# Low part of the last sample's cached V pages split between GpSimd and VectorE, with a second completion semaphore

A Trainium2 kernel in raw Bass, reviewed for correctness before it was run.

## The reference

~~~python
import math
import jax, jax.numpy as jnp
from jax import lax
import numpy as np
D_MODEL = 1024
BATCH = 1
SEQ = 256
DEPTH = 2
DEC_BATCH = 8
DEC_SEQ = 8
PAST_LEN = 2048
PAGE_SIZE = 128
HEAD_DIM = 128
DN_HEADS = 4
MOBA_HEADS = 4
DN_WIDTH = DN_HEADS * HEAD_DIM
MOBA_WIDTH = MOBA_HEADS * HEAD_DIM
MIX_WIDTH = DN_WIDTH + MOBA_WIDTH
DN_CONV = 4
DN_CHUNK = 64
MOBA_BLOCK = 256
MOBA_TOPK = 3
MOBA_QCHUNK = 32
SC_CONV = 3
FFN_CONV = 3
D_FF = 2816
N_ATT_LAYERS = (DEPTH + 1) // 2
N_CONV_LAYERS = DEPTH // 2
OFF_DN_QKV = 0
OFF_DN_Z = 3 * DN_WIDTH
OFF_DN_BETA = OFF_DN_Z + DN_WIDTH
OFF_DN_A = OFF_DN_BETA + DN_HEADS
OFF_MB_QKV = OFF_DN_A + DN_HEADS
IN_MIX_WIDTH = OFF_MB_QKV + 3 * MOBA_WIDTH
DEEPNORM_ALPHA = (2.0 * DEPTH) ** 0.25
DEEPNORM_BETA = (8.0 * DEPTH) ** -0.25
LN_EPS = 1e-5
NORM_EPS = 1e-6
NEG_INF = -1e30
kernel_name = "hybrid_gdn_moba_shortconv_step"
def layer_norm(x, g, b):
    xf = x.astype(jnp.float32)
    mu = jnp.mean(xf, -1, keepdims=True)
    var = jnp.mean(jnp.square(xf - mu), -1, keepdims=True)
    return ((xf - mu) * lax.rsqrt(var + LN_EPS) * g.astype(jnp.float32) + b.astype(jnp.float32)).astype(x.dtype)
def rms_norm(x):
    xf = x.astype(jnp.float32)
    return xf * lax.rsqrt(jnp.mean(jnp.square(xf), -1, keepdims=True) + NORM_EPS)
def l2_norm(x):
    xf = x.astype(jnp.float32)
    return xf * lax.rsqrt(jnp.sum(jnp.square(xf), -1, keepdims=True) + NORM_EPS)
def causal_dwconv(x, w, buf):
    width = w.shape[0]
    t = x.shape[1]
    xp = jnp.concatenate([buf.astype(x.dtype), x], axis=1)
    y = xp[:, 0:t] * w[0]
    for i in range(1, width):
        y = y + xp[:, i:i + t] * w[i]
    return y, xp[:, t:]
def gated_delta_rule(q, k, v, g, beta, s0):
    bsz, t, h, _ = q.shape
    c = min(DN_CHUNK, t)
    n = -(-t // c)
    pad = n * c - t
    def chunks(a):
        a = jnp.pad(a, ((0, 0), (0, pad)) + ((0, 0),) * (a.ndim - 2))
        a = a.reshape((bsz, n, c) + a.shape[2:])
        return jnp.moveaxis(a, (1, 3), (0, 2))
    qc, kc, vc, gc, bc = (chunks(a) for a in (q, k, v, g, beta))
    incl = jnp.tril(jnp.ones((c, c), bool))
    strict = jnp.tril(jnp.ones((c, c), bool), -1)
    eye = jnp.eye(c, dtype=jnp.float32)
    def step(s, inp):
        qi, ki, vi, gi, bi = inp
        gcum = jnp.cumsum(gi, -1)
        diff = gcum[..., :, None] - gcum[..., None, :]
        decay = jnp.where(incl, jnp.exp(jnp.where(incl, diff, 0.0)), 0.0)
        kb = ki * bi[..., None]
        lower = jnp.where(strict, jnp.einsum('bhid,bhjd->bhij', kb, ki) * decay, 0.0)
        tmat = lax.linalg.triangular_solve(eye + lower, jnp.broadcast_to(eye, lower.shape),
                                           left_side=True, lower=True, unit_diagonal=True)
        u = tmat @ (vi * bi[..., None])
        w = tmat @ (kb * jnp.exp(gcum)[..., None])
        v_new = u - w @ s
        intra = jnp.einsum('bhid,bhjd->bhij', qi, ki) * decay
        out = (qi * jnp.exp(gcum)[..., None]) @ s + intra @ v_new
        g_last = gcum[..., -1:]
        s = s * jnp.exp(g_last)[..., None] + jnp.einsum('bhcd,bhce->bhde', ki * jnp.exp(g_last - gcum)[..., None], v_new)
        return s, out
    s, out = lax.scan(step, s0, (qc, kc, vc, gc, bc))
    out = jnp.moveaxis(out, (0, 2), (1, 3)).reshape(bsz, n * c, h, -1)[:, :t]
    return out, s
def moba_attend(q, k_all, v_all, pos0):
    bsz, t, h, dh = q.shape
    length = k_all.shape[1]
    nb = -(-length // MOBA_BLOCK)
    pad = nb * MOBA_BLOCK - length
    kp = jnp.pad(k_all, ((0, 0), (0, pad), (0, 0), (0, 0)))
    vp = jnp.pad(v_all, ((0, 0), (0, pad), (0, 0), (0, 0)))
    kb = jnp.moveaxis(kp.reshape(bsz, nb, MOBA_BLOCK, h, dh), 3, 1)
    vb = jnp.moveaxis(vp.reshape(bsz, nb, MOBA_BLOCK, h, dh), 3, 1)
    k_mean = jnp.mean(kb.astype(jnp.float32), axis=3)
    qh = jnp.moveaxis(q, 2, 1)
    q_pos = pos0 + jnp.arange(t)
    own = q_pos // MOBA_BLOCK
    gate = jnp.einsum('bhtd,bhnd->bhtn', qh.astype(jnp.float32), k_mean)
    gate = jnp.where(jnp.arange(nb)[None, :] < own[:, None], gate, NEG_INF)
    n_sel = min(MOBA_TOPK, nb)
    _, sel = lax.top_k(gate, n_sel)
    sel_ok = jnp.arange(n_sel)[None, :] < own[:, None]
    blocks = jnp.concatenate([sel.astype(jnp.int32),
                              jnp.broadcast_to(own.astype(jnp.int32)[None, None, :, None], (bsz, h, t, 1))], -1)
    ok = jnp.concatenate([sel_ok, jnp.ones((t, 1), bool)], -1)
    r = n_sel + 1
    qc = math.gcd(t, MOBA_QCHUNK)
    nq = t // qc
    qs = jnp.moveaxis(qh.reshape(bsz, h, nq, qc, dh), 2, 0)
    bs = jnp.moveaxis(blocks.reshape(bsz, h, nq, qc, r), 2, 0)
    ps = q_pos.reshape(nq, qc)
    oks = ok.reshape(nq, qc, r)
    kflat = kb.reshape(bsz, h, nb, MOBA_BLOCK * dh)
    vflat = vb.reshape(bsz, h, nb, MOBA_BLOCK * dh)
    slopes = jnp.asarray(2.0 ** (-8.0 * np.arange(1, h + 1) / h), jnp.float32)
    scale = dh ** -0.5
    def attend(args):
        qi, bi, pi, oki = args
        idx = bi.reshape(bsz, h, qc * r, 1)
        kg = jnp.take_along_axis(kflat, idx, axis=2).reshape(bsz, h, qc, r, MOBA_BLOCK, dh)
        vg = jnp.take_along_axis(vflat, idx, axis=2).reshape(bsz, h, qc, r, MOBA_BLOCK, dh)
        s_pos = bi[..., None] * MOBA_BLOCK + jnp.arange(MOBA_BLOCK)
        dist = pi[:, None, None] - s_pos
        allowed = oki[:, :, None] & (dist >= 0)
        logits = (jnp.einsum('bhqd,bhqrsd->bhqrs', qi.astype(jnp.float32), kg.astype(jnp.float32)) * scale
                  - slopes[:, None, None, None] * dist.astype(jnp.float32))
        logits = jnp.where(allowed, logits, NEG_INF)
        p = jax.nn.softmax(logits.reshape(bsz, h, qc, r * MOBA_BLOCK), axis=-1).reshape(logits.shape)
        return jnp.einsum('bhqrs,bhqrsd->bhqd', p, vg.astype(jnp.float32)).astype(q.dtype)
    out = lax.map(attend, (qs, bs, ps, oks))
    out = jnp.moveaxis(out, 0, 2).reshape(bsz, h, t, dh)
    return jnp.moveaxis(out, 1, 2).reshape(bsz, t, h * dh)
def mix_even(x, pos0, past_kv, s0, conv0, w_in, conv_w, a_log, dt_bias, norm_w, w_out):
    bsz, t, _ = x.shape
    hcat = x @ w_in
    dn_qkv = hcat[..., OFF_DN_QKV:OFF_DN_Z]
    dn_z = hcat[..., OFF_DN_Z:OFF_DN_BETA]
    dn_b = hcat[..., OFF_DN_BETA:OFF_DN_A]
    dn_a = hcat[..., OFF_DN_A:OFF_MB_QKV]
    mb_qkv = hcat[..., OFF_MB_QKV:].reshape(bsz, t, 3, MOBA_HEADS, HEAD_DIM)
    qkv, conv_new = causal_dwconv(dn_qkv, conv_w, conv0)
    qkv = jax.nn.silu(qkv).reshape(bsz, t, 3, DN_HEADS, HEAD_DIM)
    q = l2_norm(qkv[:, :, 0]) * HEAD_DIM ** -0.5
    k = l2_norm(qkv[:, :, 1])
    v = qkv[:, :, 2].astype(jnp.float32)
    beta = jax.nn.sigmoid(dn_b.astype(jnp.float32))
    g = -jnp.exp(a_log.astype(jnp.float32)) * jax.nn.softplus(dn_a.astype(jnp.float32) + dt_bias.astype(jnp.float32))
    o_dn, s = gated_delta_rule(q, k, v, g, beta, s0.astype(jnp.float32))
    o_dn = rms_norm(o_dn) * norm_w.astype(jnp.float32) * jax.nn.silu(dn_z.reshape(bsz, t, DN_HEADS, HEAD_DIM).astype(jnp.float32))
    o_dn = o_dn.reshape(bsz, t, DN_WIDTH).astype(x.dtype)
    mq, mk, mv = mb_qkv[:, :, 0], mb_qkv[:, :, 1], mb_qkv[:, :, 2]
    if past_kv is None:
        k_all, v_all = mk, mv
    else:
        k_all = jnp.concatenate([past_kv[0].astype(mk.dtype), mk], axis=1)
        v_all = jnp.concatenate([past_kv[1].astype(mv.dtype), mv], axis=1)
    o_mb = moba_attend(mq, k_all, v_all, pos0)
    y = jnp.concatenate([o_dn, o_mb], axis=-1) @ w_out
    return y, s.astype(x.dtype), conv_new, mk, mv
def shortconv_mix(x, w_in, conv_w, buf, w_out):
    gate_b, gate_c, xh = jnp.split(x @ w_in, 3, axis=-1)
    u, buf_new = causal_dwconv(gate_c * xh, conv_w, buf)
    return (gate_b * u) @ w_out, buf_new
def conv_ffn(x, w_up, conv_w, buf, w_down):
    u, gt = jnp.split(x @ w_up, 2, axis=-1)
    uc, buf_new = causal_dwconv(u, conv_w, buf)
    return (jax.nn.gelu(uc, approximate=False) * gt) @ w_down, buf_new
def trunk(x, pos0, past_kv, dn_s0, dn_c0, sc_c0, ffn_c0, w_in_mix, dn_conv_w, dn_a_log, dn_dt_bias, dn_norm_w,
          w_out_mix, w_in_sc, sc_conv_w, w_out_sc, ln_mix_g, ln_mix_b, w_up, ffn_conv_w, w_down, ln_ffn_g, ln_ffn_b):
    ks, vs, dns, dncs, sccs, ffcs = [], [], [], [], [], []
    for layer in range(DEPTH):
        i = layer // 2
        if layer % 2 == 0:
            y, s, dnc, k_new, v_new = mix_even(x, pos0, past_kv(i), dn_s0[i], dn_c0[i], w_in_mix[i], dn_conv_w[i],
                                               dn_a_log[i], dn_dt_bias[i], dn_norm_w[i], w_out_mix[i])
            ks.append(k_new)
            vs.append(v_new)
            dns.append(s)
            dncs.append(dnc)
        else:
            y, scc = shortconv_mix(x, w_in_sc[i], sc_conv_w[i], sc_c0[i], w_out_sc[i])
            sccs.append(scc)
        x = layer_norm(DEEPNORM_ALPHA * x + y, ln_mix_g[layer], ln_mix_b[layer])
        y, ffc = conv_ffn(x, w_up[layer], ffn_conv_w[layer], ffn_c0[layer], w_down[layer])
        ffcs.append(ffc)
        x = layer_norm(DEEPNORM_ALPHA * x + y, ln_ffn_g[layer], ln_ffn_b[layer])
    return x, jnp.stack(ks), jnp.stack(vs), jnp.stack(dns), jnp.stack(dncs), jnp.stack(sccs), jnp.stack(ffcs)
def setup_inputs(seed: int = 0) -> dict:
    key = jax.random.key(seed)
    keys = iter(jax.random.split(key, 32))
    def nrm(shape, scale=1.0):
        return jax.random.normal(next(keys), shape, jnp.float32) * scale
    n_pages = PAST_LEN // PAGE_SIZE
    n_used = DEC_BATCH * n_pages
    n_pool = n_used + max(1, n_used // 4)
    kv_shape = (N_ATT_LAYERS, n_pool, PAGE_SIZE, MOBA_HEADS, HEAD_DIM)
    page_table = jax.random.permutation(next(keys), n_pool)[:n_used].reshape(DEC_BATCH, n_pages).astype(jnp.int32)
    dt = jnp.exp(jax.random.uniform(next(keys), (N_ATT_LAYERS, DN_HEADS), jnp.float32, math.log(1e-3), math.log(1e-1)))
    return {
        "x_prompt": nrm((BATCH, SEQ, D_MODEL)),
        "x_sample": nrm((DEC_BATCH, DEC_SEQ, D_MODEL)),
        "cache_k": nrm(kv_shape),
        "cache_v": nrm(kv_shape),
        "state_dn": nrm((N_ATT_LAYERS, DEC_BATCH, DN_HEADS, HEAD_DIM, HEAD_DIM), 0.1),
        "state_dn_conv": nrm((N_ATT_LAYERS, DEC_BATCH, DN_CONV - 1, 3 * DN_WIDTH)),
        "state_sc_conv": nrm((N_CONV_LAYERS, DEC_BATCH, SC_CONV - 1, D_MODEL)),
        "state_ffn_conv": nrm((DEPTH, DEC_BATCH, FFN_CONV - 1, D_FF)),
        "page_table": page_table,
        "w_in_mix": nrm((N_ATT_LAYERS, D_MODEL, IN_MIX_WIDTH), D_MODEL ** -0.5),
        "dn_conv_w": nrm((N_ATT_LAYERS, DN_CONV, 3 * DN_WIDTH), DN_CONV ** -0.5),
        "dn_a_log": jnp.log(jax.random.uniform(next(keys), (N_ATT_LAYERS, DN_HEADS), jnp.float32, 1.0, 16.0)),
        "dn_dt_bias": dt + jnp.log(-jnp.expm1(-dt)),
        "dn_norm_w": 1.0 + nrm((N_ATT_LAYERS, HEAD_DIM), 0.02),
        "w_out_mix": nrm((N_ATT_LAYERS, MIX_WIDTH, D_MODEL), DEEPNORM_BETA * MIX_WIDTH ** -0.5),
        "w_in_sc": nrm((N_CONV_LAYERS, D_MODEL, 3 * D_MODEL), D_MODEL ** -0.5),
        "sc_conv_w": nrm((N_CONV_LAYERS, SC_CONV, D_MODEL), SC_CONV ** -0.5),
        "w_out_sc": nrm((N_CONV_LAYERS, D_MODEL, D_MODEL), DEEPNORM_BETA * D_MODEL ** -0.5),
        "ln_mix_g": 1.0 + nrm((DEPTH, D_MODEL), 0.02),
        "ln_mix_b": nrm((DEPTH, D_MODEL), 0.02),
        "w_up": nrm((DEPTH, D_MODEL, 2 * D_FF), D_MODEL ** -0.5),
        "ffn_conv_w": nrm((DEPTH, FFN_CONV, D_FF), FFN_CONV ** -0.5),
        "w_down": nrm((DEPTH, D_FF, D_MODEL), DEEPNORM_BETA * D_FF ** -0.5),
        "ln_ffn_g": 1.0 + nrm((DEPTH, D_MODEL), 0.02),
        "ln_ffn_b": nrm((DEPTH, D_MODEL), 0.02),
    }
def reference(x_prompt, x_sample, cache_k, cache_v, state_dn, state_dn_conv, state_sc_conv, state_ffn_conv, page_table,
              w_in_mix, dn_conv_w, dn_a_log, dn_dt_bias, dn_norm_w, w_out_mix, w_in_sc, sc_conv_w, w_out_sc,
              ln_mix_g, ln_mix_b, w_up, ffn_conv_w, w_down, ln_ffn_g, ln_ffn_b):
    bp = x_prompt.shape[0]
    dt = x_prompt.dtype
    dn0 = jnp.zeros((N_ATT_LAYERS, bp, DN_HEADS, HEAD_DIM, HEAD_DIM), dt)
    dnc0 = jnp.zeros((N_ATT_LAYERS, bp, DN_CONV - 1, 3 * DN_WIDTH), dt)
    scc0 = jnp.zeros((N_CONV_LAYERS, bp, SC_CONV - 1, D_MODEL), dt)
    ffc0 = jnp.zeros((DEPTH, bp, FFN_CONV - 1, D_FF), dt)
    y_prompt, k_p, v_p, dn_p, dnc_p, scc_p, ffc_p = trunk(
        x_prompt, 0, lambda i: None, dn0, dnc0, scc0, ffc0, w_in_mix, dn_conv_w, dn_a_log, dn_dt_bias, dn_norm_w,
        w_out_mix, w_in_sc, sc_conv_w, w_out_sc, ln_mix_g, ln_mix_b, w_up, ffn_conv_w, w_down, ln_ffn_g, ln_ffn_b)
    db, n_pages = page_table.shape
    past_len = n_pages * PAGE_SIZE
    def past_kv(i):
        kp = cache_k[i, page_table].reshape(db, past_len, MOBA_HEADS, HEAD_DIM)
        vp = cache_v[i, page_table].reshape(db, past_len, MOBA_HEADS, HEAD_DIM)
        return kp, vp
    y_sample, k_s, v_s, dn_s, dnc_s, scc_s, ffc_s = trunk(
        x_sample, past_len, past_kv, state_dn, state_dn_conv, state_sc_conv, state_ffn_conv, w_in_mix, dn_conv_w,
        dn_a_log, dn_dt_bias, dn_norm_w, w_out_mix, w_in_sc, sc_conv_w, w_out_sc, ln_mix_g, ln_mix_b, w_up,
        ffn_conv_w, w_down, ln_ffn_g, ln_ffn_b)
    return (y_prompt, y_sample, k_p, v_p, k_s, v_s, dn_p, dn_s, dnc_p, dnc_s, scc_p, scc_s, ffc_p, ffc_s)
_drawn_inputs = setup_inputs
def setup_inputs(seed=0):
    import zlib
    import numpy as np
    out = dict(_drawn_inputs(seed))
    spreads = {}
    factors = {'dn_norm_w': 8.0, 'cache_v': 2.867}
    for name, (base, spread) in spreads.items():
        noise = np.random.default_rng([zlib.crc32(name.encode()), seed]).standard_normal(out[name].shape)
        drawn = base * np.exp(spread * noise) if base else spread * noise
        out[name] = __import__('jax').numpy.asarray(drawn.astype(out[name].dtype))
    for name, factor in factors.items():
        out[name] = (out[name] * factor).astype(out[name].dtype)
    return out
~~~

## The kernel before

This version passed the check below.

Parts that the change does not touch are left out, as marked.

~~~python
from contextlib import ExitStack
import concourse.bass as bass
from concourse import mybir
F32 = mybir.dt.float32
F32R = mybir.dt.float32r
I32 = mybir.dt.int32
ALU = mybir.AluOpType
ACT = mybir.ActivationFunctionType
AX = mybir.AxisListType
P = 128
D = 1024
KD = D // P
SEQ, NB, NT = 256, 8, 8
SMP = NB * NT
TOK = SEQ + SMP
H, HD = 4, 128
PAST, PAGE, POOL = 2048, 128, 160
NPG = PAST // PAGE
BLK = 256
NBLK = PAST // BLK
TOPK = 3
DFF = 2816
KF = DFF // P
DNW = 3 * H * HD
ALPHA = 4.0 ** 0.25
SCALE = HD ** -0.5
LN_EPS, NORM_EPS = 1e-5, 1e-6
NEG = -1e30
SLOPES = [2.0 ** (-8.0 * (h + 1) / H) for h in range(H)]
TILES = [(0, 128), (128, 128), (256, 64)]
WD = 356
WF = 348
LD, LF = 344, 336
SLOT_MIX, SLOT_OUT, SLOT_FFN, SLOT_DOWN, SLOT_SC = 7, 2, KF // 2, 6, 6
S_MIX = 0
S_OUT = S_MIX + SLOT_MIX
S_UP = [S_OUT + SLOT_OUT]
S_DOWN = [S_UP[0] + SLOT_FFN]
S_SC = S_DOWN[0] + SLOT_DOWN
S_SCO = S_SC + SLOT_SC
S_UP.append(S_SCO + SLOT_OUT)
S_DOWN.append(S_UP[1] + SLOT_FFN)
S_END = S_DOWN[1] + SLOT_DOWN
CREDIT = 4
PA_DN, PA_SC, PA_LMG, PA_LMB, PA_NW, PA_N = 0, 48, 72, 88, 104, 105
PB_F, PB_LFG, PB_LFB, PB_N = 0, 66, 82, 98
PC_N = 66
SEMS = """
params_in xtok_in hist_in wba_in pt_in raw_in k_in0 k_in1 v_in0 v_in1 s0_in0 stores
hi_done lo_done chunk_done rel_act conv_step
kT_mm kT_hi kT_lo q_fp q_hi q_lo s_mm biased summed own_mm own_biased row shifted p_exp pT_mm pT_hi pT_lo recip
v_hi v_lo v_mm o_row o_mm o_hi o_lo
gelu_done h_done hh_done hid_ready sc_prod
pe_step act_step dve_step pool_step
""".split()
class Steps:
    def __init__(self, sem, names):
        self.sem, self.names, self.made = sem, names, []
        self.value = {n: i + 1 for i, n in enumerate(names)}
    def up(self, ins, name):
        self.made.append(name)
        assert self.names[len(self.made) - 1] == name, (name, len(self.made))
        ins.then_inc(self.sem, 1)
    def wait(self, eng, name):
        eng.wait_ge(self.sem, self.value[name])
STEPS = {
    "pe": """
xT0 xT1 xT2 xT3 xT4 xT5 xT6 xT7 parT histT ba dntail0 dntail1 dntail2 ss0 ss1 ss2 ss3 ss4 ss5 ss6 ss7 cum0 kk0 tok0
cum1 kk1 cum2 tok1 kk2 tok2 invw0 invw1 invw2 ksT invw3 invw4 invw5 ks2 invu3 invu4 invu5 invw6 invw7 invw8 invu6
invu7 invu8 invw9 invw10 invu9 invu10 invw11 invw12 invu11 invu12 invw13 invw14 invu13 invu14 invw15 invw16 invu15
invu16 vn0 vn2 o0 st0 o2 ks1 stS0 vn1 stS1 o1 st1 stS2 stS3 oss0 oss1 oss2 oss3 kvT0 kvT1 kvT2 ps0 ps1 kvT3 kvT4 kvT5
pT0 pT1 pT2 po0 po1 f0_hist mean0 stat0 f0_tail0 f0_tail1 f0_tail2 f0_tail3 f0_tail4 f0_tail5 mean1 stat1
sc_hist sc_tail0 sc_tail1 f1_hist mean2 stat2 f1_tail0 f1_tail1 f1_tail2 f1_tail3 f1_tail4 f1_tail5 mean3 stat3 yT0
# ... lines 74 to 115 left out
def trunk_program(nc, a, o):
    ctx = ExitStack()
    with ctx:
        def sb(name, shape, dt=F32, stack=ctx):
            return stack.enter_context(nc.sbuf_tensor(name, shape, dt))
        s = {n: ctx.enter_context(nc.semaphore(n)) for n in SEMS}
        bank = [ctx.enter_context(nc.psum_tensor(f"bank{i}", [P, 512], F32)) for i in range(8)]
# ... lines 123 to 184 left out
        s3 = ExitStack()
        vring = sb("vring", [P, 2, 4, 512], stack=s3)
        sbias = sb("sbias", [P, 2, 576], stack=s3)
        keyb = sb("keyb", [P, 512], stack=s3)
# ... lines 189 to 223 left out
        PE, AC, DV, PO = step["pe"], step["act"], step["dve"], step["pool"]
        spares = [0, 0, 0]
        def spare(e):
            spares[e] += 1
            return scrap[:, e, spares[e] - 1:spares[e]]
        def t4(x, n=P):
            return x.rearrange("p (h c) -> p h c", h=H)
        def tri(t):
            return (upper[:], lower[:]) if t < 2 else (upper8[:], lower8[:])
        def mid(x, n):
            return x.rearrange("p (a c) -> p a c", a=1).to_broadcast([x.shape[0], n, x.shape[1]])
        def last(x, n):
            return x.rearrange("p (c a) -> p c a", a=1).to_broadcast([x.shape[0], x.shape[1], n])
        def gate(i, t, n=P):
            return gates[0:n, i, 4 * t:4 * t + 4]
        B_, X_, NX, L1, EB, BETA, G_, GC, EGC, NBE, KD_, GL, EGL = range(13)
        T_ = [tP[:, 0, :], tP[:, 1, :], tS[:]]
        TT = [ttP[:, 0, :], ttP[:, 1, :], ttS[:]]
        L_ = [lP[:, 0, :], lP[:, 1, :], lS[:]]
        IN = [inP[:, 0, :], inP[:, 1, :], inS[:]]
# ... lines 244 to 254 left out
        INV = [(l, t) for l in range(7) for t in range(3) if t < 2 or l < 3]
        smp = sc0[:, 3328:4096].rearrange("p (c w) -> p c w", w=SMP)
        def head(c, t):
            return qk3[:, c, 128 * t:128 * t + 128] if t < 2 else smp[:, c, :]
        def weight(i):
            return raw[:, bass.ds(i % 2 * (KD * 512), KD * 512)].rearrange("p (k c) -> p k c", c=512)
        def vec(pack, row):
            return par[:, pack, row:row + 1]
        par2 = par[:, :, :].rearrange("p a c -> p (a c)")
        l2n = sc0[:, 0:8 * LD].rearrange("p (c w) -> p c w", w=LD)
        vr = vring[:, :, :, :].rearrange("p a j c -> p (a j c)")
        pl0 = vr[:, 0:512].rearrange("p (h c) -> p h c", h=H)
        pl1 = vr[:, 512:1536].rearrange("p (h c) -> p h c", h=H)
        pT = vr[:, 1536:3072]
        PROMPT = {1: "kv0", 3: "scores", 5: "kv1", 10: "turn", 13: "values"}
        vh = hi[:, 1].rearrange("p k c -> p (k c)").rearrange("p (w j c) -> p w j c", w=2, c=512)
        vl = lo[:, 1].rearrange("p k c -> p (k c)").rearrange("p (w j c) -> p w j c", w=2, c=512)
        UNITS, VUNITS = 16, 8
        ALL, VALL = NB * UNITS, NB * VUNITS
        VALUES = {8: (1, 0), 10: (1, 1), 12: (1, 2), 14: (1, 3), 0: (2, 4), 2: (2, 5), 4: (2, 6), 5: (2, 7)}
        ROUND_V = {5: (1, 0), 7: (1, 1), 9: (1, 2), 11: (1, 3), 13: (1, 4), 15: (1, 5), 1: (2, 6), 3: (2, 7)}
        def place(page):
            return page % 4 * 4 + page // 4
        def after(eng, sem, value):
            if not isinstance(value, int) or value > 0:
                eng.wait_ge(s[sem], value)
        last2 = acc[:, :]
        mbh = mb[:, :].rearrange("p (c w) -> p c w", w=TOK)
        CONV = [48, 48 + 3 * KF + 3 * KD]
        REL = [32, 32 + KF + KD]
        TAIL_BANK = (4, 7, 6)
        REL_SC, CONV_SC = 32 + KF, 48 + 3 * KF
        def hraw_y(t):
            return cb[0:TILES[t][1], D * t:D * t + D]
        block = ctx.enter_context(nc.Block())
        @block.sync
        def _(sp_):
            w_mix = a["w_in_mix"][0].rearrange("(k p) c -> p k c", p=P)
            w_out = a["w_out_mix"][0].rearrange("(k p) c -> p k c", p=P)
            w_sc = a["w_in_sc"][0].rearrange("(k p) c -> p k c", p=P)
            w_so = a["w_out_sc"][0].rearrange("(k p) c -> p k c", p=P)
            def slot_free(n):
                sp_.wait_ge(s["lo_done"], 2 * (n - 1))
                sp_.wait_ge(s["raw_in"], 32 * n)
            def load_whole(n, src, nk=KD):
                sp_.dma_start(weight(n)[:, 0:nk, :], src).then_inc(s["raw_in"], 32)
            sp_.dma_start(ptab[:, :], a["page_table"].rearrange("(a b) n -> a (b n)", a=1)).then_inc(s["pt_in"], 16)
            sp_.dma_start(xtok[:, 0:2, :], a["x_prompt"][0].rearrange("(t p) d -> p t d", p=P)).then_inc(s["xtok_in"], 16)
            sp_.dma_start(xtok[0:SMP, 2, :], a["x_sample"].rearrange("b t d -> (b t) d")).then_inc(s["xtok_in"], 16)
            for n in range(SLOT_MIX):
                if n == 1:
                    sp_.wait_ge(s["raw_in"], 32)
                if n > 1:
                    slot_free(n)
                c0 = 512 * n if n < 4 else 2056 + 512 * (n - 4)
                load_whole(n, w_mix[:, :, c0:c0 + 512])
            slot_free(S_OUT)
            load_whole(S_OUT, w_out[:, :, 0:512])
            DV.wait(sp_, "stS3")
            AC.wait(sp_, "oT1")
            DV.wait(sp_, "pages")
            def load_pages(ring, cache, landed, n):
                words = [sp_.value_load(pair[0:1, 2 * n + j:2 * n + j + 1], min_val=0, max_val=POOL * POOL - 1)
                         for j in range(2)]
                for j, w in enumerate(words):
                    for u, x in enumerate((w % POOL, w // POOL)):
                        sp_.dma_start(ring[:, n % 2, 2 * j + u, :], cache[bass.ds(x, 1)].rearrange("o p h d -> (o p) (h d)"))\
                           .then_inc(s[f"{landed}{n % 2}"], 16)
            for n in range(4 * NB + 5):
                if n < 4 * NB:
                    after(sp_, "kT_mm", 4 * n - 4)
                    load_pages(kring, a["cache_k"][0], "k_in", n)
                if n == 5:
                    PE.wait(sp_, "po1")
                if n >= 5:
                    after(sp_, "v_lo", 2 * (n - 5) - 2)
                    load_pages(vring, a["cache_v"][0], "v_in", n - 5)
            sp_.wait_ge(s["stores"], 16 * 11)
            slot_free(S_OUT + 1)
            load_whole(S_OUT + 1, w_out[:, :, 512:1024])
            def feed_forward(layer):
                w_up = a["w_up"][layer].rearrange("(k p) c -> p k c", p=P)
                w_dn = a["w_down"][layer].rearrange("(k p) c -> p k c", p=P)
                with sp_.Fori(0, SLOT_FFN) as i:
                    slot_free(i + S_UP[layer])
                    w = weight(i + S_UP[layer])
                    sp_.dma_start(w[:, :, 0:256], w_up[:, :, bass.ds(i * 256, 256)]).then_inc(s["raw_in"], 16)
                    sp_.dma_start(w[:, :, 256:512], w_up[:, :, bass.ds(i * 256 + DFF, 256)]).then_inc(s["raw_in"], 16)
                with sp_.Fori(0, 2) as i:
                    for k in range(3):
                        n = 3 * i + (S_DOWN[layer] + k)
                        nk = min(KD, KF - KD * k)
                        slot_free(n)
                        load_whole(n, w_dn[:, KD * k:KD * k + nk, bass.ds(i * 512, 512)], nk)
            feed_forward(0)
            with sp_.Fori(0, 4) as i:
                slot_free(i + S_SC)
                w = weight(i + S_SC)
                sp_.dma_start(w[:, :, 0:256], w_sc[:, :, bass.ds(i * 256 + D, 256)]).then_inc(s["raw_in"], 16)
                sp_.dma_start(w[:, :, 256:512], w_sc[:, :, bass.ds(i * 256 + 2 * D, 256)]).then_inc(s["raw_in"], 16)
            with sp_.Fori(0, 2) as i:
                slot_free(i + (S_SC + 4))
                load_whole(i + (S_SC + 4), w_sc[:, :, bass.ds(i * 512, 512)])
            with sp_.Fori(0, SLOT_OUT) as i:
                slot_free(i + S_SCO)
                load_whole(i + S_SCO, w_so[:, :, bass.ds(i * 512, 512)])
            feed_forward(1)
        @block.gpsimd
        def _(pool):
# ... lines 364 to 374 left out
            PAR = [(a["dn_conv_w"].rearrange("l k (c p) -> (l k c) p", p=P), 0, PA_DN, 48),
# ... lines 376 to 426 left out
            link(pool.tensor_sub(back[:], iof[0:32, 384:401], back[:]))
            link(pool.tensor_scalar(ownb[:], c128[:, 0:120], 56.0, None, ALU.subtract))
            link(pool.tensor_sub(ownb[:], ownb[:], back[:, NPG:NPG + 1].to_broadcast([32, 120])))
            link(pool.tensor_scalar(iof[0:32, 0:120], ownb[:], 0.0, NEG, ALU.is_gt, ALU.mult))
# ... lines 431 to 452 left out
                    if INV[n - 2][0] == 0:
                        DV.wait(pool, f"inv{n - 2}")
                x = t4(lmb[n % 2][0:sz, 0:H * sz])
                PO.up(pool.tensor_tensor(x, t4(L_[t]), mid(bdiff[0:sz, l, 0:sz], H), ALU.mult), f"lm{n}")
            AC.wait(pool, "decay2")
            PE.wait(pool, "ksT")
            for h in range(H):
                x = s0[:, NB * h:NB * h + NB, :]
                PO.up(pool.tensor_tensor(x, x, last(eglS[:, NB * h:NB * h + NB], HD), ALU.mult), f"s0g{h}")
            DV.wait(pool, "state1")
            pool.dma_start(o["dn_p"][0, 0].rearrange("h d v -> d h v"), t4(spr[:, :])).then_inc(s["stores"], 16)
            for h in range(H):
                DV.wait(pool, f"stS{h}")
                pool.dma_start(o["dn_s"][0, :, h].rearrange("b d v -> d b v"), s0[:, NB * h:NB * h + NB, :])\
                    .then_inc(s["stores"], 16)
            DV.wait(pool, "keyb")
            for kv, (op, os_) in enumerate((("k_p", "k_s"), ("v_p", "v_s"))):
                AC.wait(pool, f"kvtok{3 * kv + 2}")
                pool.dma_start(o[op][0, 0].rearrange("(t p) h d -> p t (h d)", p=P), kvtok[:, kv, 0:2, :]).then_inc(s["stores"], 16)
                pool.dma_start(o[os_][0].rearrange("b t h d -> (b t) (h d)"), kvtok[0:SMP, kv, 2, :]).then_inc(s["stores"], 16)
            for n in range(VALL):
                w = n % 2
                pool.wait_ge(s["v_hi"], n + 1)
                pool.tensor_tensor(vl[:, w], vring[:, n // 2 % 2, 2 * w:2 * w + 2, :], vh[:, w], ALU.subtract)\
                    .then_inc(s["v_lo"], 1)
            def accumulate(n):
                for m in range(1, KD - 2):
                    DV.wait(pool, f"r{n}_{m}")
                    if m > 1:
                        PO.wait(pool, f"accs{n}_{m - 1}")
                    PO.up(pool.tensor_tensor(lnt[:, 0, :], xres[:, 0, :] if m == 1 else lnt[:, 0, :], xres[:, m, :],
                                             ALU.add), f"accs{n}_{m}")
                    if m == 1:
                        AC.wait(pool, f"sq{n}_0")
                        PO.up(pool.tensor_copy(lnt[:, 1, :], sq[:, 0, :]), f"accq{n}_0")
                    AC.wait(pool, f"sq{n}_{m}")
                    PO.wait(pool, f"accq{n}_{m - 1}")
                    PO.up(pool.tensor_tensor(lnt[:, 1, :], lnt[:, 1, :], sq[:, m % 2, :], ALU.add), f"accq{n}_{m}")
            def normed_lo(n):
                for m in range(KD):
                    AC.wait(pool, f"lnh{n}_{m}")
                    PO.up(pool.tensor_tensor(xl[:, m, :], xres[:, m, :], xh[:, m, :], ALU.subtract), f"x{n}_{m}")
            cb3 = cb[:, :].rearrange("p (c w) -> p c w", w=WF)
            def history(name, src, n):
                pool.dma_start(rows[32:48, 0:P * n], src.rearrange("b k c -> (b k) c")).then_inc(s["hist_in"], 16)
                PO.up(pool.memset(cb3[:, 0:n, 0:2], 0.0), f"{name}_zero")
            def tails(name, n, op, os_):
# ... lines 500 to 508 left out
                pool.dma_start(os_.rearrange("b k c -> (b k) c"), rows[2:18, 0:P * n]).then_inc(s["stores"], 16)
            pool.wait_ge(s["o_hi"], NB)
            pool.wait_ge(s["o_lo"], NB)
            pool.wait_ge(s["stores"], 16 * 11)
            history("f0", a["state_ffn_conv"][0], KF)
# ... lines 514 to 540 left out
        def _(act):
            def copy(out, in_):
                return act.activation(out, in_, ACT.Copy)
            def split_hi(n, p):
                act.wait_ge(s["raw_in"], 32 * n + 32)
# ... lines 546 to 588 left out
            def to_heads(i):
                return lambda j: copy(mbh[:, 4 * i + j, :], bank[j][:, 0:TOK]).then_inc(s["rel_act"], 1)
            def l2_logs(cs):
                for c in cs:
# ... lines 593 to 711 left out
            def queries(b):
                act.wait_ge(s["q_fp"], b + 1)
                copy(qph[:, b % 2], qpf[:, b % 2]).then_inc(s["q_hi"], 1)
            def v_hi(n):
                act.wait_ge(s[f"v_in{n // 2 % 2}"], 64 * (n // 4 + 1))
                after(act, "v_mm", n - 1)
                copy(vh[:, n % 2], vring[:, n // 2 % 2, 2 * (n % 2):2 * (n % 2) + 2, :]).then_inc(s["v_hi"], 1)
            def exponentials(c):
                act.wait_ge(s["shifted"], c + 1)
# ... lines 721 to 733 left out
            def out_rows(d):
                act.wait_ge(s["v_mm"], VUNITS * d + VUNITS)
                act.wait_ge(s["recip"], d + 1)
                after(act, "o_mm", d)
                act.activation(orow[:, :], bank[5][0:SMP, :], ACT.Identity, scale=rinv[:, 2 * (d % 2) + 1:2 * (d % 2) + 2])\
                   .then_inc(s["o_row"], 1)
            def out_hi(d):
                act.wait_ge(s["o_mm"], d + 1)
                copy(xh[:, 4:8, SEQ + NT * d:SEQ + NT * d + NT], bank[6][:, 0:32].rearrange("p (h t) -> p h t", h=H))\
                    .then_inc(s["o_hi"], 1)
            act.preload_act_table(ACT.Exp)
            prompt(0)
# ... lines 746 to 748 left out
            for b in range(NB + 2):
                for u in range(UNITS):
# ... lines 751 to 764 left out
                    if u == 13 and b < NB - 1:
                        queries(b + 1)
            act.wait_ge(s["v_mm"], VALL)
            split_hi(S_OUT, 1)
            def square(n, m):
# ... lines 770 to 875 left out
        def _(dve):
# ... lines 877 to 1014 left out
            for n, (l, t) in enumerate(INV):
# ... lines 1016 to 1022 left out
                else:
                    PE.wait(dve, f"invu{n}")
                    off = 256 if t == 2 else 0
                    tt(T_[t], T_[t], bank[u][0:sz, 0:H * sz], ALU.subtract)
                    DV.up(tt(TT[t], TT[t], bank[v][0:sz, off:off + H * sz], ALU.subtract), f"inv{n}")
                if (l, t) == (0, 2):
                    PE.wait(dve, "ks2")
# ... lines 1030 to 1067 left out
            def prompt(u):
# ... lines 1069 to 1075 left out
                if u == 3:
                    AC.wait(dve, "mixh_done")
                    DV.up(tt(xl[:, 0:4, :], oT, xh[:, 0:4, :], ALU.subtract), "mixl_done")
                if u == 4:
                    PE.wait(dve, "ps0")
# ... lines 1081 to 1102 left out
                if u == 2:
                    for g in range(NPG):
                        ins = dve.tensor_scalar(keyb[32 * (g // 4):32 * (g // 4) + 32, PAGE * (g % 4):PAGE * (g % 4) + PAGE],
                                                c128[:, :], back[:, g:g + 1], slope[:, 0:1], ALU.subtract, ALU.mult)
                    DV.up(ins, "keyb")
                if u == 15:
                    for t in range(2):
                        AC.wait(dve, f"poh{t}")
                        DV.up(tt(xl[:, 4:8, 128 * t:128 * t + 128], t4(bank[5 + t][:, :]),
                                 xh[:, 4:8, 128 * t:128 * t + 128], ALU.subtract), f"pol{t}")
                    AC.wait(dve, "voh")
                    DV.up(tt(vol[:, :], kvtok[0:SMP, 1, 2, :], voh[:, :], ALU.subtract), "vol")
            DV.up(dve.memset(qpf[:, :, :, :], 0.0), "rowc0")
            dve.memset(pen[:, NBLK:NBLK + 1], 0.0)
# ... lines 1117 to 1130 left out
            def kT_lo(n):
                dve.wait_ge(s["kT_hi"], n + 1)
                tt(kTl[:, n % 3, :], bank[n % 3][:, :], kTh[:, n % 3, :], ALU.subtract).then_inc(s["kT_lo"], 1)
            def queries(b):
                after(dve, "own_mm", b - 1)
                for h in range(H):
                    ins = dve.tensor_copy(qpf[:, b % 2, h, NT * h:NT * h + NT],
                                          mb[:, TOK * h + SEQ + NT * b:TOK * h + SEQ + NT * b + NT])
                ins.then_inc(s["q_fp"], 1)
            def queries_lo(b):
                dve.wait_ge(s["q_hi"], b + 1)
                tt(qpl[:, b % 2], qpf[:, b % 2], qph[:, b % 2], ALU.subtract).then_inc(s["q_lo"], 1)
            def bias(b, g):
                dve.wait_ge(s["s_mm"], b * UNITS + (4 * g + 4))
                after(dve, "p_exp", b - 1)
                q = slice(32 * g, 32 * g + 32)
                dve.scalar_tensor_tensor(out=sbias[q, b % 2, 0:512], in0=bank[3 + g % 2][0:32, :], scalar=SCALE,
# ... lines 1148 to 1163 left out
            def ranks(c):
                A, B = [rk[:, i, :].rearrange("p (n m) -> p n m", m=NBLK) for i in range(2)]
# ... lines 1166 to 1172 left out
            def shifts(c):
                link(dve.tensor_scalar(pen[:, 0:NBLK], rank[:, :], TOPK - 0.5, NEG, ALU.is_gt, ALU.mult))
                link(tt(bmax[:, :], bmax[:, :], pen[:, :], ALU.add))
                link(dve.tensor_reduce(r1[:, 0:1], bmax[:, :], AX.X, ALU.max))
                after(dve, "p_exp", c)
                for g in range(4):
                    tt(shift[32 * g:32 * g + 32, 0:2], pen[:, 2 * g:2 * g + 2], r1[:, 0:1].to_broadcast([32, 2]), ALU.subtract)
                tt(shift[0:32, 2:3], pen[:, NBLK:NBLK + 1], r1[:, 0:1], ALU.subtract).then_inc(s["shifted"], 1)
            def turned(c):
                dve.wait_ge(s["pT_hi"], c + 1)
                tt(pTs[:, 0:NPG, 1, :], bank[6][:, :].rearrange("p (j r) -> p j r", r=32), pTs[:, 0:NPG, 0, :], ALU.subtract)
                tt(pTs[0:SMP, NPG, 1, :], bank[7][0:SMP, 64:96], pTs[0:SMP, NPG, 0, :], ALU.subtract).then_inc(s["pT_lo"], 1)
            def reciprocals(c):
                x = 2 * (c % 2)
                dve.wait_ge(s["pT_mm"], c + 1)
                link(dve.tensor_reduce(rinv[:, x:x + 1], bank[7][0:SMP, 96:100], AX.X, ALU.add))
                dve.reciprocal(rinv[:, x + 1:x + 2], rinv[:, x:x + 1]).then_inc(s["recip"], 1)
            def out_lo(d):
                dve.wait_ge(s["o_hi"], d + 1)
                x = slice(SEQ + NT * d, SEQ + NT * d + NT)
                tt(xl[:, 4:8, x], bank[6][:, 0:32].rearrange("p (h t) -> p h t", h=H), xh[:, 4:8, x], ALU.subtract)\
                    .then_inc(s["o_lo"], 1)
            prompt(0)
            queries(0)
            queries_lo(0)
            kT_lo(0)
            kT_lo(1)
            for b in range(NB + 2):
                for u in range(UNITS):
                    if b * UNITS + u + 2 < ALL:
                        kT_lo(b * UNITS + u + 2)
                    if b == 0 and u:
                        prompt(u)
                    if 1 <= b <= NB:
                        if u == 0:
                            bias(b - 1, 3)
                            sums(b - 1, 3)
                        if u == 1:
                            maxima(b - 1)
                        if u == 2:
                            ranks(b - 1)
                        if u == 3:
                            shifts(b - 1)
                        if u == 7:
                            turned(b - 1)
                        if u == 8:
                            reciprocals(b - 1)
                    if b < NB:
                        g, at = divmod(u - 4, 4)
                        if g >= 0 and at == 0:
                            bias(b, g)
                        if g >= 0 and at == 1:
                            sums(b, g)
                        if u == 15:
                            own_bias(b)
                    if u == 10 and 2 <= b:
                        out_lo(b - 2)
                    if b < NB - 1:
                        if u == 12:
                            queries(b + 1)
                        if u == 14:
                            queries_lo(b + 1)
                    if b == NB and u == 5:
                        split_lo(S_OUT, 0)
            split_lo(S_OUT, 1)
            def residual(n, m, slot):
                chunk(slot, m % 4)
                DV.up(dve.scalar_tensor_tensor(out=xres[:, m, :], in0=xres[:, m, :], scalar=ALPHA, in1=bank[m % 4][:, 0:TOK],
                                               op0=ALU.mult, op1=ALU.add), f"r{n}_{m}")
            def norm(n, following):
                PE.wait(dve, f"mean{n}")
                DV.up(dve.tensor_copy(lnt[:, 4, :], bank[4][:, 0:TOK]), f"mean{n}")
                AC.wait(dve, f"msq{n}")
                PE.wait(dve, f"stat{n}")
                DV.up(tt(lnt[:, 3, :], bank[5][:, 0:TOK], lnt[:, 2, :], ALU.subtract), f"vara{n}")
                DV.wait(dve, f"vara{n}")
                DV.up(dve.tensor_scalar(lnt[:, 3, :], lnt[:, 3, :], 0.0, LN_EPS, ALU.max, ALU.add), f"var{n}")
                for m in range(KD):
                    ins = tt(xres[:, m, :], xres[:, m, :], lnt[:, 4, :], ALU.subtract)
                DV.up(ins, f"centred{n}")
                DV.wait(dve, f"centred{n}")
                AC.wait(dve, f"rstd{n}")
                for m in range(KD):
                    if m >= 2:
                        AC.wait(dve, f"ln{n}_{m - 2}")
                    DV.up(tt(hraw[:, m % 2, :], xres[:, m, :], lnt[:, 3, :], ALU.mult), f"t2_{n}_{m}")
# ... lines 1259 to 1293 left out
            def padded(x):
                return x.rearrange("p (b s) -> p b s", s=10)[:, :, 0:NT]
            def feed_forward(layer):
                base = S_UP[layer]
                w0 = P + PB_F if layer == 0 else 2 * P
                with dve.Fori(0, SLOT_FFN) as i:
# ... lines 1300 to 1311 left out
                    for j in (0, 1):
                        dve.wait_ge(s["hh_done"], 2 * i + (KF * layer + j + 1))
                        tt(hl[:, bass.ds(2 * i + j, 1), :], hraw[:, j:j + 1, :], hh[:, bass.ds(2 * i + j, 1), :], ALU.subtract)\
                            .then_inc(s["hid_ready"], 1)
                    split_lo(i + (base + 1), 1)
# ... lines 1317 to 1339 left out
            for i in range(2):
                n = S_SC + 4 + i
                for j in range(4):
# ... lines 1343 to 1352 left out
                    AC.wait(dve, f"sch{m}")
                    DV.up(tt(hl[:, m, :], hraw[:, m % 2, :], hh[:, m, :], ALU.subtract), f"schl{m}")
                split_lo(n + 1, 1)
            DV.up(dve.memset(spare(1), 0.0), "sc_gated")
# ... lines 1357 to 1363 left out
        def _(pe):
            def mm(out, lhsT, rhs, start=True, stop=True, **kw):
                return pe.matmul(out, lhsT, rhs, start=start, stop=stop, **kw)
            PO.wait(pe, "ident_done")
            PO.wait(pe, "const1")
            pe.wait_ge(s["xtok_in"], 32)
            for k in range(KD):
                if k >= 4:
                    DV.wait(pe, f"xres{k - 4}")
                for t, (at, n) in enumerate(TILES):
                    ins = pe.transpose(bank[k % 4][:, at:at + n], xtok[0:n, t, P * k:P * k + P], ident[0:n, 0:n])
                    if t == 0 and k < CREDIT:
                        ins.then_inc(s["chunk_done"], 1)
                PE.up(ins, f"xT{k}")
# ... lines 1378 to 1387 left out
            def project(n, xa, xb, nk, free, ready, k0=0, start=True, stop=True, panels=(0, 1), w0=0, ends=True):
                for p in panels:
                    pe.wait_ge(s["lo_done"], 2 * n + (p + 1))
                    for k in range(nk):
                        if p == 0:
                            ready(k0 + k)
                        for j in (2 * p, 2 * p + 1):
                            if start and k == 0:
                                free(j)
                            c = j % 2
                            out = bank[j][:, 0:TOK]
                            w, v = hi[:, p, w0 + k, P * c:P * c + P], lo[:, p, w0 + k, P * c:P * c + P]
                            mm(out, w, xa[:, k0 + k, :], start and k == 0, False)
                            mm(out, w, xb[:, k0 + k, :], False, False)
                            ins = mm(out, v, xa[:, k0 + k, :], False, stop and k == nk - 1)
                            if ends and k == nk - 1:
                                ins.then_inc(s["chunk_done"], 1)
            def mix_slot(i, **kw):
# ... lines 1406 to 1480 left out
            BK = ((0, 1, 2), (3, 4, 5), (6, 7, 7))
# ... lines 1482 to 1612 left out
            def transpose(n):
                b, h = divmod(n, H)
                if h == 0:
                    pe.wait_ge(s[f"k_in{b % 2}"], 64 * (b // 2 + 1))
                after(pe, "kT_lo", n - 2)
                for j in range(4):
                    ins = pe.transpose(bank[n % 3][:, P * j:P * j + P], kring[:, b % 2, j, P * h:P * h + P], ident[:, :])
                ins.then_inc(s["kT_mm"], 1)
            def score(n):
# ... lines 1622 to 1624 left out
                if h == 0:
                    after(pe, "summed", g - 1)
                out = bank[3 + g % 2][0:32, :]
                mm(out, qph[:, x, h, :], kTh[:, n % 3, :], h == 0, False)
                mm(out, qpl[:, x, h, :], kTh[:, n % 3, :], False, False)
                mm(out, qph[:, x, h, :], kTl[:, n % 3, :], False, h == H - 1).then_inc(s["s_mm"], 1)
            def own_scores(b):
                after(pe, "recip", b)
                after(pe, "pT_lo", b)
                for h in range(H):
                    ins = mm(bank[7][0:32, 0:SMP], qpf[:, b % 2, h, :], mbh[:, 4 + h, SEQ:TOK], h == 0, h == H - 1)
                ins.then_inc(s["own_mm"], 1)
            def turn(c):
                pe.wait_ge(s["p_exp"], c + 1)
                pe.wait_ge(s["own_biased"], c + 1)
                after(pe, "o_lo", c - 1)
                for j in range(4):
                    pe.transpose(bank[6][:, P * j:P * j + P], prob[:, P * j:P * j + P], ident[:, :])
                pe.transpose(bank[7][0:SMP, 64:96], prob[0:32, 512:576], ident[0:32, 0:32])
                mm(bank[7][0:SMP, 96:100], fold[:, :], dn[:, :]).then_inc(s["pT_mm"], 1)
            def values(n):
                d, w = divmod(n, VUNITS)
                if w == 0:
                    after(pe, "o_row", d)
                    pe.wait_ge(s["pT_lo"], d + 1)
                pe.wait_ge(s["v_lo"], n + 1)
                for j in range(2):
                    page = 2 * w + j
                    mm(bank[5][0:64, :], pTs[:, place(page), :, :].rearrange("p u r -> p (u r)"), vh[:, n % 2, j, :], page == 0,
                       False)
                    ins = mm(bank[5][0:32, :], pTs[:, place(page), 0, :], vl[:, n % 2, j, :], False, False)
                if w == VUNITS - 1:
                    mm(bank[5][0:32, :], pTs[0:SMP, NPG, 0, :], vol[:, :], False, False)
                    ins = mm(bank[5][0:64, :], pTs[0:SMP, NPG, :, :].rearrange("p u r -> p (u r)"), voh[:, :], False, True)
                ins.then_inc(s["v_mm"], 1)
            def outputs_of(d):
                pe.wait_ge(s["o_row"], d + 1)
                pe.wait_ge(s["pT_lo"], min(d + 2, NB))
                after(pe, "o_lo", d)
                for h in range(H):
                    ins = mm(bank[6][:, NT * h:NT * h + NT], orow[:, P * h:P * h + P], fold[0:SMP, NT * h:NT * h + NT])
                ins.then_inc(s["o_mm"], 1)
            transpose(0)
            transpose(1)
            for b in range(NB + 2):
                for u in range(UNITS):
                    n = b * UNITS + u
                    if n + 2 < ALL:
                        transpose(n + 2)
                    if n < ALL:
                        score(n)
                    if b == 0 and u in PROMPT:
                        prompt(PROMPT[u])
                    if u in VALUES and 0 <= b - VALUES[u][0] < NB:
                        if (b, u) == (1, 8):
                            DV.wait(pe, "vol")
                        values((b - VALUES[u][0]) * VUNITS + VALUES[u][1])
                    if u == 6 and 1 <= b <= NB:
                        if b == 1:
                            DV.wait(pe, "pol1")
                        turn(b - 1)
                    if u == 9 and 2 <= b:
                        outputs_of(b - 2)
                    if u == 14 and b < NB:
                        own_scores(b)
                    if (b, u) == (NB, 1):
# ... lines 1691 to 1720 left out
            def feed_forward(layer, n):
# ... lines 1722 to 1730 left out
                for i in range(2):
                    for k in range(3):
                        if i == 0 and k:
                            tails(f"f{layer}", KF, range(3 * k - 3, 3 * k))
                        nk = min(KD, KF - KD * k)
# ... lines 1736 to 1741 left out
            def out_proj(base, xa, xb, ready, n, free0, between):
# ... lines 1743 to 1746 left out
                stats(n)
            pe.wait_ge(s["o_lo"], NB)
            project(S_OUT, xh, xl, 4, nothing, nothing, 4, False, True, (0,), 4)
            project(S_OUT, xh, xl, KD, nothing, nothing, panels=(1,))
# ... lines 1751 to 1782 left out
_INS = ["x_prompt", "x_sample", "cache_k", "cache_v", "state_dn", "state_dn_conv", "state_sc_conv", "state_ffn_conv",
        "page_table", "w_in_mix", "dn_conv_w", "dn_a_log", "dn_dt_bias", "dn_norm_w", "w_out_mix", "w_in_sc", "sc_conv_w",
        "w_out_sc", "ln_mix_g", "ln_mix_b", "w_up", "ffn_conv_w", "w_down", "ln_ffn_g", "ln_ffn_b"]
_OUTS = [("y_p", (1, SEQ, D)), ("y_s", (NB, NT, D)), ("k_p", (1, 1, SEQ, H, HD)), ("v_p", (1, 1, SEQ, H, HD)),
# ... lines 1787 to 1789 left out
def kernel(**inputs):
# ... lines 1791 to 1795 left out
    a = {n: nc.dram_tensor(n, x.shape, mybir.dt.from_np(x.dtype), kind="ExternalInput").ap() for n, x in arrays.items()}
    o = {n: nc.dram_tensor(n, shape, F32, kind="ExternalOutput").ap() for n, shape in _OUTS}
    trunk_program(nc, a, o)
    r = run(nc, [arrays], core_ids=[0])
    return tuple(r.results[0][n] for n, _ in _OUTS)
~~~

## The change

In the paged-attention loop, GpSimd makes the low half of every V unit (`vring - vh`). For the last sample nothing remains to hide that work, so the change moves that sample's odd units to VectorE, and the two engines alternate. VectorE reports on a new semaphore `v_lo_dve`. A helper `lo_ready` turns "units 0..n are done" into one wait per semaphore, for both the PE and the page loader.

~~~diff
--- before.py
+++ after.py
@@ -48,9 +48,9 @@
 SEMS = """
 params_in xtok_in hist_in wba_in pt_in raw_in k_in0 k_in1 v_in0 v_in1 s0_in0 stores
 hi_done lo_done chunk_done rel_act conv_step
 kT_mm kT_hi kT_lo q_fp q_hi q_lo s_mm biased summed own_mm own_biased row shifted p_exp pT_mm pT_hi pT_lo recip
-v_hi v_lo v_mm o_row o_mm o_hi o_lo
+v_hi v_lo v_lo_dve v_mm o_row o_mm o_hi o_lo
 gelu_done h_done hh_done hid_ready sc_prod
 pe_step act_step dve_step pool_step
 """.split()
 class Steps:
@@ -272,8 +272,14 @@
         UNITS, VUNITS = 16, 8
         ALL, VALL = NB * UNITS, NB * VUNITS
         VALUES = {8: (1, 0), 10: (1, 1), 12: (1, 2), 14: (1, 3), 0: (2, 4), 2: (2, 5), 4: (2, 6), 5: (2, 7)}
         ROUND_V = {5: (1, 0), 7: (1, 1), 9: (1, 2), 11: (1, 3), 13: (1, 4), 15: (1, 5), 1: (2, 6), 3: (2, 7)}
+        def lo_by_dve(n):
+            return n >= VALL - VUNITS and n % 2 == 1
+        def lo_ready(eng, n):
+            dve_made = sum(lo_by_dve(i) for i in range(n + 1))
+            after(eng, "v_lo", n + 1 - dve_made)
+            after(eng, "v_lo_dve", dve_made)
         def place(page):
             return page % 4 * 4 + page // 4
         def after(eng, sem, value):
             if not isinstance(value, int) or value > 0:
@@ -326,9 +332,9 @@
                     load_pages(kring, a["cache_k"][0], "k_in", n)
                 if n == 5:
                     PE.wait(sp_, "po1")
                 if n >= 5:
-                    after(sp_, "v_lo", 2 * (n - 5) - 2)
+                    lo_ready(sp_, 2 * (n - 5) - 3)
                     load_pages(vring, a["cache_v"][0], "v_in", n - 5)
             sp_.wait_ge(s["stores"], 16 * 11)
             slot_free(S_OUT + 1)
             load_whole(S_OUT + 1, w_out[:, :, 512:1024])
@@ -470,8 +476,10 @@
                 AC.wait(pool, f"kvtok{3 * kv + 2}")
                 pool.dma_start(o[op][0, 0].rearrange("(t p) h d -> p t (h d)", p=P), kvtok[:, kv, 0:2, :]).then_inc(s["stores"], 16)
                 pool.dma_start(o[os_][0].rearrange("b t h d -> (b t) (h d)"), kvtok[0:SMP, kv, 2, :]).then_inc(s["stores"], 16)
             for n in range(VALL):
+                if lo_by_dve(n):
+                    continue
                 w = n % 2
                 pool.wait_ge(s["v_hi"], n + 1)
                 pool.tensor_tensor(vl[:, w], vring[:, n // 2 % 2, 2 * w:2 * w + 2, :], vh[:, w], ALU.subtract)\
                     .then_inc(s["v_lo"], 1)
@@ -1191,8 +1199,12 @@
                 dve.wait_ge(s["o_hi"], d + 1)
                 x = slice(SEQ + NT * d, SEQ + NT * d + NT)
                 tt(xl[:, 4:8, x], bank[6][:, 0:32].rearrange("p (h t) -> p h t", h=H), xh[:, 4:8, x], ALU.subtract)\
                     .then_inc(s["o_lo"], 1)
+            def v_lo(n):
+                dve.wait_ge(s["v_hi"], n + 1)
+                w = n % 2
+                tt(vl[:, w], vring[:, n // 2 % 2, 2 * w:2 * w + 2, :], vh[:, w], ALU.subtract).then_inc(s["v_lo_dve"], 1)
             prompt(0)
             queries(0)
             queries_lo(0)
             kT_lo(0)
@@ -1233,8 +1245,12 @@
                         if u == 14:
                             queries_lo(b + 1)
                     if b == NB and u == 5:
                         split_lo(S_OUT, 0)
+                    if u in ROUND_V:
+                        n = (b - ROUND_V[u][0]) * VUNITS + ROUND_V[u][1]
+                        if n < VALL and lo_by_dve(n):
+                            v_lo(n)
             split_lo(S_OUT, 1)
             def residual(n, m, slot):
                 chunk(slot, m % 4)
                 DV.up(dve.scalar_tensor_tensor(out=xres[:, m, :], in0=xres[:, m, :], scalar=ALPHA, in1=bank[m % 4][:, 0:TOK],
@@ -1646,9 +1662,9 @@
                 d, w = divmod(n, VUNITS)
                 if w == 0:
                     after(pe, "o_row", d)
                     pe.wait_ge(s["pT_lo"], d + 1)
-                pe.wait_ge(s["v_lo"], n + 1)
+                lo_ready(pe, n)
                 for j in range(2):
                     page = 2 * w + j
                     mm(bank[5][0:64, :], pTs[:, place(page), :, :].rearrange("p u r -> p (u r)"), vh[:, n % 2, j, :], page == 0,
                        False)
~~~

## The check

The check is the build for the chip, then a run in the instruction-level simulator with its race detector on. The run must end, and the outputs must be finite and agree with the reference within bounds. The ways it can end:

A. it passes
B. a data race: two accesses to the same memory (SBUF, PSUM or DRAM) that nothing orders, a PSUM bank conflict among them
C. a semaphore race: a wait that different increments can meet, or an increment or clear that is not ordered with a wait and can change what the wait sees
D. deadlock or hang: instructions wait on each other for ever, whether the build finds the cycle, the simulator stops, or the run times out
E. NaN or inf turns up in an output or on the way
F. wrong values: finite, but they differ from the reference by more than the check allows
G. a read of memory that was never written or still holds another tile's data, or an access out of bounds
H. the build refuses the kernel: no space, an operand or instruction that the hardware rules do not allow, or a check of the builder such as low-precision accumulation
I. the chip stops the program with an error

## The review, before the run

**Which units move.** `VALL` is 64 and `VUNITS` is 8, so `lo_by_dve` selects 57, 59, 61 and 63. GpSimd skips exactly these with `continue` and makes 60 increments of `v_lo`. In the VectorE loop, `ROUND_V` puts 57 at (b=8, u=7), 59 at (8, 11), 61 at (8, 15) and 63 at (9, 3), so each is issued once. At b=0 the computed n is negative and fails `n >= VALL - VUNITS`. At b=9 from u=5 on, n is 64 or more and is cut by `n < VALL`.

**Counts in `lo_ready`, as (v_lo, v_lo_dve).**
- Unit 56: (57, 0). Unit 57: (57, 1). Unit 58: (58, 1). Unit 59: (58, 2).
- Unit 60: (59, 2). Unit 61: (59, 3). Unit 62: (60, 3). Unit 63: (60, 4).
- The maxima equal the increments made. Each semaphore has one in-order producer, so no wait can be met by a foreign increment.

**Page loader.** The old wait `2 * (n - 5) - 2` is a count; the new argument `2 * (n - 5) - 3` is the matching unit index. For load m this is unit 2m-3, the last unit of load m-2, which used the same half of `vring`. Load 30 waits (57, 1) and load 31 waits (58, 2), so VectorE's reads of units 57 and 59 are covered. The first two loads get negative or zero values, which `after` skips.

**`vl[:, 1]` reuse.** GpSimd writes it for unit 55 and the PE reads it; VectorE then writes unit 57. VectorE waits `v_hi >= 58`. ScalarE's `v_hi(57)` waits `v_mm >= 56`, and `values(55)` waited `v_lo >= 56`. Both the write and the read are therefore ordered before the new write. GpSimd's remaining even units touch only `vl[:, 0]`.

**`vh` reuse.** `v_hi(59)` waits `v_mm >= 58`, which includes `values(57)`, which waited `v_lo_dve >= 1`. VectorE has finished reading by then.

**After the loop.** `hi[:, 1]` and `lo[:, 1]` are rewritten only after ScalarE's `act.wait_ge(s["v_mm"], VALL)`, and unit 63 needed (60, 4). GpSimd no longer makes all of the last `vring` reads, and the stack `s3` suggests that space is reused. It still waits `o_lo >= NB` before `history`. The chain `out_lo(7)`, `out_hi(7)`, `outputs_of(7)`, `out_rows(7)`, `values(63)`, `v_lo_dve >= 4` closes that.

**Deadlock.** VectorE now blocks on `v_hi` in program order.
- Unit 57 comes after `turned(7)` in the same u, so `pT_lo` is already given. `v_hi(57)` needs `values(55)` at PE (8, 5) and load 28.
- Unit 59 needs `values(57)` at PE (8, 10), which needs VectorE's u=7.
- Unit 61 needs `values(59)` at (8, 14), which needs VectorE's u=11, and load 30, which needs unit 57.
- Unit 63 needs `values(61)` at (9, 2), which needs VectorE's (8, 15), and load 31, which needs unit 59.
- `out_lo(6)` at u=10 sits before unit 59. Its `o_mm` comes from PE u=9, which needs GpSimd's unit 56 but none of the moved units.

Every edge goes to an earlier slot, of those listed above.

**Operands.** The `tt` call has the same [128, 2, 512] views as the GpSimd call. VectorE already writes `lo` panels through `split_lo`. Both SBUF inputs start at partition 0, so the Trainium skill's VectorE page gives no differing-quadrant hazard. Its SBUF page says a VectorE instruction with two SBUF inputs contends with GpSimd reads; that costs time, not correctness. The arithmetic is the same fp32 subtraction.

**Build.** There are 52 named semaphores against the 256 on the core, of which some are reserved. No `Steps` name is added, so those counts hold. `after` is defined below `lo_ready`, but before any engine body calls it.

**Least trusted place.** ScalarE's loop body is not shown, so the slots of `v_hi`, `out_rows` and `out_hi` are inferred from `ROUND_V`. A cycle would need `out_hi(6)` to come after `v_hi(61)`, and the earlier samples' `kT_hi`/`kT_lo` traffic would already forbid that. A hidden wait on `v_lo` at 64 would also hang, but none appears in any visible consumer.

Chances: A 91%, B 3%, C 1%, D 3%, E 0.3%, F 0.7%, G 0.3%, H 0.5%, I 0.2%.

Forecast: A

## The result

The version passed the check. It also gave the right result on a Trainium2 chip.

## An earlier try

An earlier version of this change deadlocked:

~~~text
DeadlockException: Deadlock detected!
simulate(): machine quiescent with 26 timeline(s) still parked — deadlock:
  core 0 I-11016: parked on DeviceAcquire { device: Engine { engine: PE, component: WAIT_STAGE }, role: OTHER, parts: DeviceParts { mask: 65535, mode: 0 } }
  core 0 I-11016: parked on SemWait { wait: SyncWait { sync_type: semaphore, id: 137, ant_name: Some("v_lo_dve"), wait_mode: sem_ge_imm, wait_value: Some(3), wait_reg: None }, receive_overhead_ns: 29 }
  core 0 I-11017: parked on DeviceAcquire { device: Engine { engine: PE, component: WAIT_STAGE }, role: OTHER, parts: DeviceParts { mask: 65535, mode: 0 } }
  core 0 I-11018: parked on DeviceAcquire { device: Engine { engine: PE, component: WAIT_STAGE }, role: OTHER, parts: DeviceParts { mask: 65535, mode: 0 } }
  core 0 I-11019: parked on DeviceAcquire { device: Engine { engine: PE, component: WAIT_STAGE }, role: OTHER, parts: DeviceParts { mask: 65535, mode: 0 } }
  core 0 I-11021: parked on DeviceAcquire { device: Engine { engine: PE, component: WAIT_STAGE }, role: OTHER, parts: DeviceParts { mask: 65535, mode: 0 } }
[cut]
~~~

From that version to this one:

~~~diff
--- before.py
+++ after.py
@@ -1240,20 +1240,20 @@
                     if u == 10 and 2 <= b:
                         out_lo(b - 2)
                     if b < NB - 1:
                         if u == 12:
                             queries(b + 1)
                         if u == 14:
                             queries_lo(b + 1)
                     if b == NB and u == 5:
                         split_lo(S_OUT, 0)
-                    if u and u - 1 in ROUND_V:
-                        n = (b - ROUND_V[u - 1][0]) * VUNITS + ROUND_V[u - 1][1]
+                    if u in ROUND_V:
+                        n = (b - ROUND_V[u][0]) * VUNITS + ROUND_V[u][1]
                         if n < VALL and lo_by_dve(n):
                             v_lo(n)
             split_lo(S_OUT, 1)
             def residual(n, m, slot):
                 chunk(slot, m % 4)
                 DV.up(dve.scalar_tensor_tensor(out=xres[:, m, :], in0=xres[:, m, :], scalar=ALPHA, in1=bank[m % 4][:, 0:TOK],
                                                op0=ALU.mult, op1=ALU.add), f"r{n}_{m}")
             def norm(n, following):
                 PE.wait(dve, f"mean{n}")
~~~

## Which parts matter

Each of these was run through the same check:

- the change without its part at lines 1237 to 1650 (from `split_lo(S_OUT, 1)`) of the kernel before: deadlocked ("DeadlockException: Deadlock detected! / simulate(): machine quiescent with 54 timeline(s) still parked — deadlock: /   core 0 I-10990: parked on DeviceAcquire { device: Engine { engine: PE, component: WAIT_STAGE }, role: OTHER, parts: DeviceParts { mask: 65535, mode: 0 } }")

## Why

**Each moved unit is made once.** `lo_by_dve` picks units 57, 59, 61 and 63. With `n = (b - ROUND_V[u][0]) * VUNITS + ROUND_V[u][1]`, VectorE issues them at (b, u) = (8, 7), (8, 11), (8, 15) and (9, 3). GpSimd skips the same four, which leaves 60 increments of `v_lo` and 4 of `v_lo_dve`.

The earlier try decides how little slack this has. It tested `u - 1 in ROUND_V`, so each unit came one slot later: 57 at (8, 8), 59 at (8, 12), 63 at (9, 4). Unit 61 belongs to key 15 and would need u = 16, but `range(UNITS)` ends at 15. Unit 61 was never issued, and `v_lo_dve` stood at 2.

- On PE, `values(61)` comes at (9, 2), where `lo_ready` asks for `v_lo_dve` 3. The tool message shows PE parked on `v_lo_dve` with wait value 3.
- On VectorE, the next increment in program order is unit 63 at (9, 4). It waits `v_hi` 64.
- On ScalarE, that `v_hi` has `after(act, "v_mm", n - 1)`, so it needs `v_mm` 62, which `values(61)` gives.

PE thus waits for a third increment that only unit 63 could supply, and unit 63 waits for PE. By the counts, the one-slot delay alone closes no cycle, though no run tries it alone; the dropped unit does.

**Both sides of the count must change together.** The run without VectorE's call site and without PE's `lo_ready` deadlocked. In that version nothing increments `v_lo_dve`, while the loader still calls `lo_ready(sp_, 2 * (n - 5) - 3)`. Load 30 asks for unit 57, hence `v_lo_dve` 1, and is never issued. `v_lo` stops at 58, with unit 58, because unit 60 needs load 30. PE's old wait in `values(58)` asks for 59. The printed message for that run names no semaphore, so this path rests on the counting.

**Reuse of `vring`.** Load m overwrites the half last read by units 2m-4 and 2m-3. The argument is a unit index, where the old wait was a count. Load 30 waits (57, 1) and load 31 waits (58, 2), so VectorE's reads of 57 and 59 are finished. Had the old wait stayed, load 31 would ask `v_lo` 60, which GpSimd reaches only with unit 62, itself part of load 31: a deadlock by the counts. Load 30 would ask 58, which unit 58 supplies without proof that VectorE has read 57. Not run.

**Reuse of `vl` and `vh`.** Before VectorE writes `vl[:, 1]` for unit 57 it waits `v_hi` 58. ScalarE's `v_hi(57)` waits `v_mm` 56, so `values(55)` has read the old contents, and that call had waited for GpSimd's write. Unit 59 repeats this: `v_hi(59)` waits `v_mm` 58, and `values(57)` waited `v_lo_dve` 1, so VectorE has also finished with `vh`.

**VectorE now blocks in program order.** `out_lo(6)` at (8, 10) precedes unit 59 at (8, 11), and `turned(7)` precedes unit 57 inside (8, 7). The PE steps that units 57 and 59 need through `v_hi`, `values(55)` at (8, 5) and `values(57)` at (8, 10), depend only on earlier VectorE slots.

**After the loop.** `pool.wait_ge(s["o_lo"], NB)` puts GpSimd's later writes behind VectorE's last `vring` read. That chain runs back through `out_lo(7)` to `values(63)` and `v_lo_dve` 4.

**Not settled.** No run removes the loader's conversion or GpSimd's `continue` alone. Nothing measures whether the split saves time.

## On a chip

The version also gave the right result on a Trainium2 chip, so correctness there was observed and does not rest on the simulator alone. Speed stays open: the Trainium skill's SBUF page says a VectorE instruction with two SBUF inputs contends with a GpSimd instruction that reads SBUF, and an even and an odd unit that overlap in time are such a pair. No timing is given.

## The review in hindsight

The review was right. The deciding step was placing the four units at (8, 7), (8, 11), (8, 15) and (9, 3) and concluding "so each is issued once". That is precisely the property the earlier try lacked: there unit 61 fell past the end of the slot loop, and PE stopped at `v_lo_dve` 3.

The table of pairs, up to "Unit 63: (60, 4)", and the deadlock walk, where "Every edge goes to an earlier slot" holds for the edges it lists, supported the rest. The review also saw that the loader's argument had turned from a count into a unit index. Its least trusted place, the slots of `v_hi`, `out_rows` and `out_hi`, did no harm. The runs show no real flaw in the review.

## What to carry to other kernels

When work moves to another engine through a slot table, count that every unit is issued exactly once. Look hardest at keys on the edge of the loop, since an offset of one slot can silently drop the last key. When one counting semaphore is split in two, work out the pair of counts for every consumer and convert producers and consumers together. Then trace the newly blocking engine in its program order, because its waits now hold up everything behind them.
